# A change to a kernel

A Trainium2 kernel in Tile. Each change is traced through the code before it is run; then its result is given, and at the end why.

## The inputs

From the reference program:

~~~python
D_MODEL = 1024
BATCH = 1
SEQ = 256
DEPTH = 2
CTX_LEN = 256
GRID_W = 64
EPS = 1e-6
ROPE_BASE = 10000.0
BLOCK = 128
A_HEADS = 4
A_QK = 32
A_V = 2 * A_QK
A_W = A_HEADS * A_V
B_HEADS = 6
B_KV = 2
B_HD = 64
WINDOW = 128
B_W = B_HEADS * B_HD
C_HEADS = 4
C_DK = 48
C_DV = 96
C_GATE_RANK = 16
C_GATE_NORM = 16.0
C_CHUNK = 64
C_W = C_HEADS * C_DV
MIX_W = A_W + B_W + C_W
A_QK_W = A_HEADS * 2 * A_QK
B_KV_W = B_KV * B_HD
C_QK_W = C_HEADS * C_DK
IN_SIZES = (A_QK_W, A_QK_W, A_W, B_W, B_KV_W, B_KV_W, C_QK_W, C_QK_W, C_W, C_W, 2 * C_GATE_RANK)
IN_W = 2 * A_QK_W + A_W + B_W + 2 * B_KV_W + 2 * C_QK_W + 2 * C_W + 2 * C_GATE_RANK
D_FF = 2816
N_EXPERTS = 8
TOP_K = 2
D_FF_EXPERT = 3584
kernel_name = 'hybrid_diffattn_swa_gla_moe_prefix_trunk'
_drawn_inputs = setup_inputs
def setup_inputs(seed: int = 0) -> dict:
    key = jax.random.key(seed)
    ks = jax.random.split(key, 26)
    f32 = jnp.float32
    n_dense = (DEPTH + 1) // 2
    n_moe = DEPTH // 2
    def nrm(k, shape, fan_in, gain=1.0):
        return jax.random.normal(k, shape, f32) * (gain * fan_in ** -0.5)
    def gain(k, shape):
        return 1.0 + 0.05 * jax.random.normal(k, shape, f32)
    return {
        'x': jax.random.normal(ks[0], (BATCH, SEQ, D_MODEL), f32),
        'c': jax.random.normal(ks[1], (BATCH, D_MODEL), f32),
        'ctx': jax.random.normal(ks[2], (BATCH, CTX_LEN, D_MODEL), f32),
        'c_ctx': jax.random.normal(ks[3], (D_MODEL,), f32),
        'norm1_g': gain(ks[4], (DEPTH, D_MODEL)),
        'norm2_g': gain(ks[5], (DEPTH, D_MODEL)),
        'ada_w': nrm(ks[6], (DEPTH, D_MODEL, 6 * D_MODEL), D_MODEL, 0.5),
        'ada_b': 0.02 * jax.random.normal(ks[7], (DEPTH, 6 * D_MODEL), f32),
        'w_in': nrm(ks[8], (DEPTH, D_MODEL, IN_W), D_MODEL),
        'w_out': nrm(ks[9], (DEPTH, MIX_W, D_MODEL), MIX_W),
        'a_lambda': 0.1 * jax.random.normal(ks[10], (DEPTH, 4, A_QK), f32),
        'a_norm_g': gain(ks[11], (DEPTH, A_V)),
        'b_sink': jax.random.normal(ks[12], (DEPTH, B_HEADS), f32),
        'c_gate_w2': nrm(ks[13], (DEPTH, 2, C_GATE_RANK, C_HEADS * C_DK), C_GATE_RANK),
        'c_gate_b': 1.0 + 0.1 * jax.random.normal(ks[14], (DEPTH, 2, C_HEADS * C_DK), f32),
        'c_norm_g': gain(ks[15], (DEPTH, C_DV)),
        'ffn_w_gate': nrm(ks[16], (n_dense, D_MODEL, D_FF), D_MODEL),
        'ffn_w_up': nrm(ks[17], (n_dense, D_MODEL, D_FF), D_MODEL),
        'ffn_w_down': nrm(ks[18], (n_dense, D_FF, D_MODEL), D_FF),
        'moe_router': nrm(ks[19], (n_moe, D_MODEL, N_EXPERTS), D_MODEL),
        'moe_w_gate': nrm(ks[20], (n_moe, N_EXPERTS, D_MODEL, D_FF_EXPERT), D_MODEL),
        'moe_w_up': nrm(ks[21], (n_moe, N_EXPERTS, D_MODEL, D_FF_EXPERT), D_MODEL),
        'moe_w_down': nrm(ks[22], (n_moe, N_EXPERTS, D_FF_EXPERT, D_MODEL), D_FF_EXPERT),
        'final_g': gain(ks[23], (D_MODEL,)),
    }
def setup_inputs(seed=0):
    import zlib
    import numpy as np
    out = dict(_drawn_inputs(seed))
    spreads = {}
    factors = {'a_lambda': 4.475, 'a_norm_g': 4.74, 'b_sink': 8.0, 'c_gate_b': 5.132, 'c_norm_g': 5.649}
    for name, (base, spread) in spreads.items():
        noise = np.random.default_rng([zlib.crc32(name.encode()), seed]).standard_normal(out[name].shape)
        drawn = base * np.exp(spread * noise) if base else spread * noise
        out[name] = jnp.asarray(drawn.astype(out[name].dtype))
    for name, factor in factors.items():
        out[name] = (out[name] * factor).astype(out[name].dtype)
    return out
~~~

## The kernel

This version passes the check below. Parts that the changes do not touch are left out, as marked.

~~~python
import itertools
import math
from contextlib import ExitStack
import numpy as np
import concourse.bass as bass
import concourse.tile as tile
from concourse import mybir
from concourse._compat import with_exitstack
F32 = mybir.dt.float32
F32R = mybir.dt.float32r
BF = mybir.dt.bfloat16
I32 = mybir.dt.int32
U32 = mybir.dt.uint32
AF = mybir.ActivationFunctionType
OP = mybir.AluOpType
# ... lines 16 to 18 left out
KD = 8
TOK = 512
DFF = 2816
NE = 8
FE = 3584
# ... lines 24 to 76 left out
class Plan:
# ... lines 78 to 82 left out
    def add(self, engine, us, f, after=(), rank=0.0, take=(), give=(), order=()):
        after = [a for a in after if a is not None] + [self.last[n] for n in order if n in self.last]
# ... lines 85 to 93 left out
    def run(self):
        ends, clock, order = {}, {}, []
# ... lines 96 to 102 left out
        while ready:
            best = None
            for i, t in ready.items():
                engine, us, f, after, rank, take, give = self.ops[i]
# ... lines 107 to 119 left out
            engine, us, f, after, rank, take, give = self.ops[i]
# ... lines 121 to 143 left out
def trunk(ctx: ExitStack, tc: tile.TileContext, A, out, dbg=None):
# ... lines 145 to 150 left out
    ring = ctx.enter_context(tc.tile_pool(name="ring", bufs=1))
# ... lines 152 to 154 left out
    k2 = phase.enter_context(tc.tile_pool(name="k2", bufs=1))
    def P2(nm="big"):
        return ps.tile([128, 2, 512], F32, name=nm, tag="big", bufs=2)
    def P1(shape=(128, 512), nm="sm"):
        return ps.tile(list(shape), F32, name=nm, tag="sm", bufs=4)
    def KT(shape=(128, 512), dt=F32, nm="t"):
        return longs.tile(list(shape), dt, name=nm, tag="long", bufs=24)
    def K2(shape=(128, 512), dt=F32, nm="t"):
        return k2.tile(list(shape), dt, name=nm, tag="work", bufs=10)
# ... lines 164 to 176 left out
    tt = nc.vector.tensor_tensor
    ts = nc.vector.tensor_scalar
    stt = nc.vector.scalar_tensor_tensor
    mm = nc.tensor.matmul
# ... lines 181 to 192 left out
    ident = C("ident")
# ... lines 194 to 199 left out
        return ring.tile([128, 2048], F32, name="raw", tag="raw", bufs=2)[:, :nk * cols].rearrange("p (k f) -> p k f", k=nk)
    def rsqrt_steps(get, scale, nm):
        w = []
        def begin():
            dst, src = get()
# ... lines 205 to 217 left out
    def rsqrt(dst, src, scale, nm, between=None):
# ... lines 219 to 234 left out
    def start():
# ... lines 236 to 249 left out
        def turned(i, h):
            w[i, h] = P1(nm="xtp")
            for k in range(4):
                nc.tensor.transpose(w[i, h][:, k * 128:(k + 1) * 128], w["x"][:, i, (h * 4 + k) * 128:(h * 4 + k + 1) * 128], ident)
# ... lines 254 to 295 left out
    def rsqrt_ops(get, scale, nm, after, rank, give=()):
# ... lines 297 to 300 left out
    def parts(make, n, after, rank, take=(), give=(), order=()):
# ... lines 302 to 311 left out
    class Weights:
        def __init__(self, load, us, nk, n, rank, views, pieces=None, rings=("hi", "lo"), after=(), load_rank=None):
# ... lines 314 to 317 left out
            for k in range(nk):
# ... lines 319 to 324 left out
                first = h if k == 0 else first
# ... lines 326 to 331 left out
    def ada(l, b0, nb, rings, rank, after=()):
        w = {"raw": []}
        n = nb * 128
        per = KD // len(rings)
# ... lines 336 to 345 left out
        def products(i):
# ... lines 347 to 354 left out
        def turned():
            w["pt"] = P1((128, nb, 4, 32), nm="adat")
            for m in range(nb):
                nc.tensor.transpose(w["pt"][:, m].rearrange("p g c -> p (g c)"), w["rows"][:, m * 128:(m + 1) * 128], ident)
        def sums():
            o = mods[l][:, b0:b0 + nb, :]
            nc.vector.tensor_reduce(o, w["pt"][:, :, :, 0:2].rearrange("p m g s -> p m s g"), axis=AX.X, op=OP.add)
# ... lines 362 to 377 left out
    def split(dst_hi, dst_lo, src, pieces=1):
# ... lines 379 to 384 left out
    def squares(k, t0, t1, after, rank, place=None):
        n = t1 - t0
        if k == 0:
            def first():
# ... lines 389 to 452 left out
    def norm_mod(l, sec_sc, g, sec_sh, after, rank, lead=None):
        a = consts.tile([128, KD, 2], F32, name=f"a{sec_sc}_{l}")
        t, tiles, shared = {}, {}, {}
# ... lines 456 to 461 left out
        def places():
            for x in ("hi", "lo"):
                t[x] = k16.tile([128, KD, 512], F32R, name="h" + x, tag="b16", bufs=2)
        one = len(after) == 1
        last = None
        for half, before in enumerate(after):
# ... lines 468 to 476 left out
            if half == 0:
                first = add("none", 0.0, places, [b], rank, ["b16", "b16"])
# ... lines 479 to 490 left out
        hi = ring.tile([128, 2048], F32R, name="whi", tag="hi", bufs=2)[:, :n].rearrange("p (k f) -> p k f", k=shape[1])
# ... lines 492 to 496 left out
        raw = wraw(4, cols)
# ... lines 498 to 504 left out
        mm(o, lh, rh, start=start, stop=False)
        mm(o, lh, rl, start=False, stop=False)
        mm(o, ll, rh, start=False, stop=stop)
    def gated(l, kk, p, halves):
        for half in halves:
            s = slice(half * 256, half * 256 + 256)
            stt(xT[:, kk, s], p[:, s], mods[l][:, 16 + kk, 1 - half:2 - half], xT[:, kk, s], op0=OP.mult, op1=OP.add)
# ... lines 512 to 555 left out
    def new_hl():
        wh = ring.tile([128, 2048], F32R, name="whi", tag="hi", bufs=2)
        wl = ring.tile([128, 2048], F32R, name="wlo", tag="lo", bufs=2)
        return wh, wl
    def accumulators(kinds):
# ... lines 561 to 569 left out
        take, give, mate, first = [], [], [], False
        for j, x in enumerate(kinds):
            first = x == "big" and not first
# ... lines 573 to 576 left out
    def group(weights, n_out, one, us, rank, take, korder=False, needs=lambda j, kk: ()):
        last, base = {}, 0
        for w in weights:
            todo = [(j, k) for j in range(n_out) for k in range(len(w.ready))]
# ... lines 581 to 595 left out
    def group_halves(weights, starts, one, ranks, take, tiles):
        last = {}
        rows = [(w, k) for w in weights for k in range(len(w.ready))]
        for half in range(2):
            for kk, (w, k) in enumerate(rows):
                todo = [j for j, t0 in enumerate(starts) if t0 < half * 256 + 256]
# ... lines 602 to 614 left out
    def weights_C(l, hk, rank, load_rank=None):
        def pieces(w, k):
            wh, wl = [v[:, k].rearrange("p (a b) -> p a b", a=8) for v in w.w]
# ... lines 618 to 642 left out
    def mixing(l, base, t, tiles, wC, started=None):
# ... lines 644 to 646 left out
        src = A["w_in"][l]
# ... lines 648 to 658 left out
        def dmajor(ws, outs, rank, korder=False):
# ... lines 660 to 664 left out
            ends = group(ws, len(outs), one, lambda j: 0.0013 * (TOK - outs[j][3]), rank, take, korder,
# ... lines 666 to 668 left out
        def tmajor(ws, nm, ts_, fin, rank):
# ... lines 670 to 675 left out
            ends = group(ws, len(ts_), one, lambda j: 0.49, rank, take, False, lambda j, kk: of_tile(kk))
# ... lines 677 to 713 left out
        def prepC(i, rank, after=()):
# ... lines 715 to 794 left out
        def step(dr, i, rank, first=False, update=True):
# ... lines 796 to 830 left out
        def outC(i, have, rank):
# ... lines 832 to 870 left out
            def turned():
                w["tp"] = P1((128, 3, 128), nm="tpC")
                tf = w["t"].rearrange("p h f -> p (h f)")
                for j in range(3):
                    nc.tensor.transpose(w["tp"][:, j, :], tf[:, j * 128:(j + 1) * 128], ident)
# ... lines 876 to 887 left out
        def groupC(rank):
            def places():
                for j in range(2):
                    mix["C", j] = k2.tile([128, 3, 512], F32R, name="mixC", tag="mixC", bufs=2)
                G["S"] = k2.tile([128, 2, 2, 96], F32, name="stC", tag="stC", bufs=1)
# ... lines 893 to 935 left out
        def high_low(o, src_, q0_, n, after, rank, give=()):
            return parts(lambda: [(*[v[:, q0_:] for v in o()], src_()[:, q0_:])], n, after, rank, ["long", "work"], give)[1]
        def new_keys(nm):
            def places():
                keys[nm] = KT(dt=F32R, nm="thi"), K2(dt=F32R, nm="tlo")
                return keys[nm]
# ... lines 942 to 969 left out
        def scores(o, b, g, qs, k, nk, more=False):
# ... lines 971 to 992 left out
        def unit(qt, i, S, S_us, after, rank, highest_, scale, final):
            nk = 256 if qt < 2 else 512
# ... lines 995 to 1007 left out
        def unitA(tq, qt, hh, first, i, rank):
# ... lines 1009 to 1018 left out
            def difference():
                e, nk = u["e"], u["nk"]
# ... lines 1021 to 1081 left out
        def finA(tq, rank):
# ... lines 1083 to 1099 left out
            def spread():
                w["pr"] = P1(nm="rbA")
                for i, qt in enumerate(qts):
                    for j in range(2):
                        mm(w["pr"][64 * j:64 * j + 64, qt * 128:(qt + 1) * 128], w["r"][:, i, j:j + 1].to_broadcast([128, 64]),
                           ident, start=True, stop=True)
# ... lines 1106 to 1108 left out
            def places():
                mix["A", tq] = KT(dt=F32R, nm="thi"), K2(dt=F32R, nm="tlo")
                return mix["A", tq]
# ... lines 1112 to 1119 left out
        def out_C(m, rank, have):
            def load():
                outs[m // 2] = k2.tile([128, 3, 256], F32, name="oCw", tag="sp", bufs=2)
# ... lines 1123 to 1127 left out
            def products(k):
# ... lines 1129 to 1141 left out
        outs = {}
        R = base
# ... lines 1144 to 1178 left out
        R = base + 600
# ... lines 1180 to 1184 left out
        units = []
# ... lines 1186 to 1204 left out
    def out_proj(l, base, mix, done, end, squares_place=None):
        last = l == 1
        q0 = 256 if last else 0
        src = A["w_out"][l]
# ... lines 1209 to 1227 left out
        R = base + 5200
# ... lines 1229 to 1233 left out
        for c in range(2):
            R = base + 5200 + 100 * c
            halves = [slice(q0, TOK)] if last or c == 0 else [slice(0, 256), slice(256, TOK)]
            for h, s in enumerate(halves):
                packed = len(halves) == 2
                at, take, give, mate = accumulators(["sm"] * 2 if packed else ["sm"] * 4 if last and c == 1 else ["big"] * 4)
                ends = {}
                order = [(m, g) for m in range(4) for g in range(2)]
                if packed and h == 1:
                    order = [(m, g) for x in range(2) for g in range(2) for m in (x, x + 2)]
                pe = None
                for m, g in order:
                    def product(m=m, g=g, c=c, s=s, at=at, packed=packed):
                        p = at(m // 2)[:, m % 2 * 256:m % 2 * 256 + 256] if packed else at(m)[:, s]
                        w = wB[c] if g else wA
                        ms = m * 128 if g else c * 512 + m * 128
                        for k, x in enumerate(groups[g]):
                            ph, pl_ = mix[x]
                            mm3(p, w.w[0][:, k, ms:ms + 128], w.w[1][:, k, ms:ms + 128], ph[:, s], pl_[:, s], g + k == 0, g * k == 2)
# ... lines 1253 to 1282 left out
    def ffn(base, t, tiles, first_rank):
# ... lines 1284 to 1292 left out
        for g in range(2):
            f0 = g * 1408
            H = []
            ready = []
            for ci, (c0, cn) in enumerate(((0, 512), (512, 512), (1024, 384))):
                R = base + 1000 * g + 100 * ci
                n = cn // 128
                gu = []
                for i, w_ in enumerate((wg, wu)):
                    if (g, ci, i) == (0, 0, 0):
# ... lines 1303 to 1315 left out
                        ends = group_halves(ws, [0] * 4, one, (R, R + 1), take, tiles)
                    else:
                        ws = weights(w_, [(f0 + c0, cn)], R + 10 * i)
                        at, take, give, mate = accumulators((["sm"] * 4 if (g, ci, i) == (0, 0, 1) else ["big", "big", "sm", "sm"])[:n])
                        ends, prev = {}, None
                        for hk in range(2):
                            for m in range(n):
# ... lines 1323 to 1327 left out
                                prev = ends[m] = add("PE", 2.6, lambda w=ws[hk], m=m, hk=hk, at=at: chunk_product(w, m, hk, at),
                                                     after, R + 10 * i, take[m] if new else (), ws[hk].rings if end else (),
                                                     ["big"] if new and "big" in take[m] else ())
                    read += list(ends.values())
                    gu.append((at, give, ends))
                (at_g, give_g, ends_g), (at_u, give_u, ends_u) = gu
                prev = [None, None]
                for m in range(n):
                    w = {}
                    def gate(m=m, w=w, at=at_g):
                        w["sg"] = K2(nm="fsg")
                        act(w["sg"], at(m), AF.Silu)
                    def make(w=w):
                        w["h"] = KT(dt=F32R, nm="fhh"), KT(dt=F32R, nm="fhl")
                        return [(*w["h"], w["sg"])]
                    a = silu = prev[0] = add("ACT", 0.52, gate, [ends_g[m], prev[0]], R + 12, ["work"], give_g[m])
                    a = prev[1] = add("DVE", 0.62, lambda m=m, w=w, at=at_u: tt(w["sg"], w["sg"], at(m), op=OP.mult),
                                      [a, ends_u[m], prev[1]], R + 12, (), give_u[m])
                    ready.append(parts(make, 512, [a], R + 12, ["long", "long"], ["work"])[1])
                    H.append(w)
                for x in range(2):
                    if fill:
                        ada(*fill.pop(0), ["mixC", "mixC"], R + 12 + x, read[-1:])
# ... lines 1351 to 1354 left out
            for c in range(2):
                R = base + 1000 * g + 400 + 100 * c
# ... lines 1357 to 1360 left out
                for h, s in enumerate([slice(0, 256), slice(256, TOK)] if final else [slice(0, TOK)]):
                    at, take, give, mate = accumulators(["sm"] * 2 if final else ["big", "big", "sm", "sm"])
                    prev, ends, pe = {}, {}, None
                    order = [(i, m) for m in range(4) for i in range(3)] if final else [(i, m) for i in range(3) for m in range(4)]
                    if final and h == 1:
                        order = [(i, m) for x in range(2) for i in range(3) for m in (x, x + 2)]
                    for i, m in order:
                        def product(i=i, m=m, w=ws[i], at=at, s=s, final=final, H=H, k0=k0s[i]):
                            p = at(m // 2)[:, m % 2 * 256:m % 2 * 256 + 256] if final else at(m)
                            ms = slice(m * 128, m * 128 + 128)
                            for k in range(len(w.ready)):
                                hh, hl = H[k0 + k]["h"]
                                mm3(p, w.w[0][:, k, ms], w.w[1][:, k, ms], hh[:, s], hl[:, s], i + k == 0,
                                    i == 2 and k == len(w.ready) - 1)
                        kn = len(ws[i].ready)
                        after = [*ws[i].ready, *ready[k0s[i]:k0s[i] + kn], ends.get(m)]
                        new = m not in ends
                        tk = (take[m // 2] if m % 2 == 0 else ()) if final else take[m]
                        finish = m == 3 and (h == 1 or not final)
                        after.append(pe)
                        pe = ends[m] = prev[i, m] = add("PE", 0.0013 * (s.stop - s.start) * kn, product, after, R + h * 50,
                                                   tk if new else (), ws[i].rings if finish else (),
                                                   ["big"] if new and "big" in tk else ())
                    used += list(ends.values())
                    before = None
                    for m in range(4):
                        kk = c * 4 + m
                        def onto(m=m, kk=kk, at=at, final=final, h=h):
                            for x in ((h,) if final else range(2)):
                                v = slice(x * 256, x * 256 + 256)
# ... lines 1391 to 1393 left out
                        e = ends[m // 2 * 2 + 1 if final else mate[m]]
                        before = add("DVE", 0.0016 * (s.stop - s.start), onto, [ends[m], e, before, mod[0, 40 + kk]], R + 3, (), gv)
                        if g == 1:
                            q = squares(kk, s.start, s.stop, [before, silu], R + 4)
                            for x in range(2):
                                if s.start < x * 256 + 256 and s.stop > x * 256:
                                    sums[x].append(q)
                if fill:
                    ada(*fill.pop(0), ["mixC", "mixC"], R + 12, read[-1:])
# ... lines 1403 to 1406 left out
    before = [have_x[0]]
    wC = []
    for k in range(0, KD, 2):
        before = ada(0, k, 2, ["long"] * 4, k - 10, before)
        before = ada(0, 8 + k, 2, ["long"] * 4, k - 9, before)
        if k % 4 == 0:
            wC.append(weights_C(0, k // 4, 0.005 + k / 100, k - 9))
    t, tiles = norm_mod(0, 1, g1g[0], 0, [have_x], 0)
    mix, done, end = mixing(0, 0, t, tiles, wC)
    sums = out_proj(0, 0, mix, done, end)
    t, tiles = norm_mod(0, 4, g2g[0], 3, sums, 52, 49)
    sums = ffn(6000, t, tiles, 52.005)
    t, tiles = norm_mod(1, 1, g1g[1], 0, sums, 7505, 7502)
    wC = [weights_C(1, hk, 7505.005 + 0.04 * hk, 8100) for hk in range(2)]
    outs = [("qC", 0, 0, 0), ("kC", 0, 256, 0), ("kC", 1, 384, 0), ("qC", 1, 128, 256)]
    at, take, give, mate = accumulators(["big"] * 4)
    def first_products(j, kk, w, k, s):
        o = outs[j][2]
        mm3(at(j)[:, s], w.w[0][:, k, o:o + 128], w.w[1][:, k, o:o + 128], t["hi"][:, kk, s], t["lo"][:, kk, s],
            kk == 0, kk == KD - 1)
    ends = group_halves(wC, [o[3] for o in outs], first_products, (8110, 8111), take, tiles)
# ... lines 1428 to 1434 stand in the diff
        return n < len(todo) and todo[n][1] == 0 and todo[n][0] % 2 == 0
    def expert(e):
        return [A[n][0, bass.ds(e, 1)].rearrange("o d f -> (o d) f") for n in wnames]
    def parts_in(w, c, j):
        return [w[j][hk * 512:(hk + 1) * 512, c * 512:c * 512 + 512] for hk in range(2)]
# ... lines 1440 to 1473 stand in the diff
        return ring.tile([128, 2048], F32, name="mraw", tag="raw", bufs=2).rearrange("p (k f) -> p k f", k=4)
    places = []
    splits = [0]
    parts = {}
    def new_parts():
        n = splits[0] % 3
        splits[0] += 1
        t = [mo.tile([128, 2048], F32R, name="mhi", tag="hi", bufs=1) if n == 2 else
# ... lines 1482 to 1488 left out
    def prepare(i, hi=(0, 2), lo=(0, 2), n=2):
        if i >= len(slots):
            return
        if i not in parts:
            parts[i] = new_parts()
        raw, c = home[i], 4 // n
        for j in range(n):
            for k in range(c * j, c * j + c, 1 if isinstance(raw, list) else c):
                v = slice(k, k + (1 if isinstance(raw, list) else c))
                h, l = [t[:, v] for t in parts[i]]
                w = raw[k][:, None] if isinstance(raw, list) else raw[:, v]
                if j in range(*hi):
                    copy_act(h, w)
                if j in range(*lo):
# ... lines 1503 to 1509 stand in the diff
        places.extend([t[:, 0], t[:, 1]])
    def early(i):
        if i in (5, 6):
            load([KT(nm="early") for _ in range(4)], i)
            return
        if i > 3:
            places.append(ring_raw())
        load(places[i] if i < 4 else places[-1], i)
    R = 15400
# ... lines 1519 to 1525 left out
    for j in range(4):
        x = add("ACT", 0.52, lambda j=j: prepare(0, (j, j + 1), (0, 0), 4), [x, *done["w_out"].ready], R + j, ["hi", "lo"] if j == 0 else ())
        if j < 2:
            add("DVE", 0.6, lambda j=j: prepare(0, (4, 4), (j, j + 1), 4), [x], R + j)
    x = early_loads[1]
    for j in range(2):
        x = add("ACT", 0.52, lambda j=j: prepare(1, (j, j + 1), (0, 0), 4), [x, *done["w_out"].ready], R + 4 + j, ["hi", "lo"] if j == 0 else ())
    fgain = consts.tile([128, KD], F32)
    final = {}
    def final_load():
        final["r"] = K2((KD, 128), nm="prow")
        nc.sync.dma_start(out=final["r"], in_=A["final_g"].rearrange("(k p) -> k p", p=128))
    def final_turned():
        final["p"] = P1(nm="ppt")
        nc.tensor.transpose(final["p"][:, :KD], final["r"], ident[:KD, :KD])
    x = add("DMA", 0.45, final_load, [have_x[0]], 10300, ["work"])
    x = add("PE", 0.1, final_turned, [x], 10300, ["sm"], ["work"])
    add("DVE", 0.1, lambda: ts(fgain, final["p"][:, :KD], -0.5, None, op0=OP.mult), [x], 10300, (), ["sm"])
    by_hand = ctx.enter_context(ExitStack())
    by_hand.enter_context(tc.manual_schedule())
    plan.run()
    dump("xa1", xT)
    a2, a2_part = amul(1, 4, g2g[1], "a2_1")
    a2_part()
    phase.close()
    mo = ctx.enter_context(tc.tile_pool(name="moe", bufs=1))
    load(mo.tile([128, 4, 512], F32, name="more0"))
    sumsq["t"] = sumsq_last
    h2 = [KT(nm="h2").rearrange("p (k t c) -> p k t c", k=2, t=2) for _ in range(4)]
# ... lines 1555 to 1561 stand in the diff
    def eight(p, src):
        for k in range(KD):
            nc.tensor.transpose(p[:, k // 4, k % 4 * 128:k % 4 * 128 + 128], src(k), ident)
    def two(t):
        return t.rearrange("p (a b) -> p a b", a=2)
    fixed = {}
    def part_tile(nm, dt=F32):
        if nm in fixed:
            fixed[nm].append(fixed[nm].pop(0))
# ... lines 1571 to 1573 left out
    def tokens(t):
        px.append(P2("xtk"))
        eight(px[t], lambda k: xT[:, k, 256 + t * 128:384 + t * 128])
    def hidden_rows(t):
        ph.append(P2("h2t"))
        eight(ph[t], lambda k: h2[k // 2][:, k % 2, t])
        copy_act(two(thi[:, t, :]), ph[t])
    def hidden_low(t):
        tt(two(tlo[:, t, :]), ph[t], two(thi[:, t, :]), op=OP.subtract)
# ... lines 1583 to 1587 left out
    prepare(1, (2, 4), (0, 0), 4)
    prepare(0, (4, 4), (2, 3), 4)
    for t in range(2):
        tokens(t)
    def gap():
        residual(0)
        prepare(0, (4, 4), (3, 4), 4)
    rsqrt(*norm.for_root(), 1.0 / D, "nr", gap)
    norm.spread()
    prepare(1, (4, 4), (0, 1), 4)
    plT = P1((NE, 256), nm="lgp")
    for k in range(KD):
        norm.gained(k)
        norm.shifted(k, h2[k // 2][:, k % 2])
        mm(plT, rt[:, k, :], h2[k // 2][:, k % 2].rearrange("p t c -> p (t c)"), start=k == 0, stop=k == KD - 1)
    prepare(1, (4, 4), (1, 3), 4)
    lgT = KT(nm="lgT")[:NE, :256]
    nc.vector.tensor_copy(lgT, plT)
    pl = P1((128, 2, NE), nm="lgt")
    for t in range(2):
        nc.tensor.transpose(pl[:, t, :], lgT[:, t * 128:(t + 1) * 128], ident[:NE, :NE])
    residual(1)
    prepare(2, (0, 2), (0, 0), 4)
# ... lines 1611 to 1615 left out
    lg = mo.tile([128, 2, NE], F32, name="lg")
    nc.vector.tensor_copy(lg, pl)
    rank = mo.tile([128, 2, NE], F32, name="rank")
    cmp_, tie = [KT(nm=nm)[:, :128].rearrange("p (t a b) -> p t a b", t=2, a=NE) for nm in ("cmp", "tie")]
    elow = C("elow").bitcast(U32).rearrange("p (a b) -> p a b", a=NE)[:, None].to_broadcast([128, 2, NE, NE])
    own = lg[:, :, :, None].to_broadcast([128, 2, NE, NE])
    oth = lg[:, :, None, :].to_broadcast([128, 2, NE, NE])
    tt(cmp_, oth, own, op=OP.is_gt)
    tt(tie, oth, own, op=OP.is_ge)
    nc.vector.copy_predicated(cmp_, elow, tie)
    nc.vector.tensor_reduce(rank, cmp_, axis=AX.X, op=OP.add)
    selb = mo.tile([128, 2, NE], F32, name="selb")
    ts(selb, rank, 2.0, None, op0=OP.is_lt)
    ppos = P1((128, 2, NE), nm="ppos")
    mm(ppos[:, 0, :], C("before"), selb[:, 0, :], start=True, stop=True)
    mm(ppos[:, 1, :], C("before"), selb[:, 1, :], start=True, stop=False)
    mm(ppos[:, 1, :], onesq, selb[:, 0, :], start=False, stop=True)
    prepare(1, (4, 4), (3, 4), 4)
    pos = mo.tile([128, 2, NE], F32, name="pos")
    stt(pos, ppos, 1.0, selb, op0=OP.add, op1=OP.mult)
    OH = {}
    def one_hot(e0):
        OH[e0 // 2] = mo.tile([128, 2, 2, 128], F32R, name="OH", tag="OH", bufs=2)
        tt(OH[e0 // 2], C("iota")[:, None, None].to_broadcast([128, 2, 2, 128]),
           pos[:, :, e0:e0 + 2, None].to_broadcast([128, 2, 2, 128]), op=OP.is_equal)
    def gathering(oh, n):
        xh, xl = [[part_tile(nm, F32R)[:, :2 * n].rearrange("p (k s) -> p k s", k=2) for _ in range(4)] for nm in ("xh", "xl")]
        def piece(k, dst, src, copy):
            p = P1((128, 2, 256), nm="gth")[:, :, :n]
            for kk in range(2):
                for t in range(2):
                    mm(p[:, kk, :], src[:, t, (k + kk) * 128:(k + kk + 1) * 128], oh[t], start=t == 0, stop=t == 1)
            copy(dst[k // 2], p)
        return (xh, xl), [lambda k=k, v=v: piece(k, *v) for k in range(0, KD, 2)
# ... lines 1650 to 1653 left out
    prepare(2, (2, 4), (0, 0), 4)
    for t in range(2):
        hidden_low(t)
    sel = mo.tile([128, 2, 2, NE], F32, name="sel")
    tv = mo.tile([128, 2, 2], F32, name="tv")
    tmp = mo.tile([128, 2, 2, NE], F32, name="tmp")
    ex = mo.tile([128, 2, 2], F32, name="ex")
    comb = mo.tile([128, 2, NE], F32, name="comb")
# ... lines 1662 to 1664 left out
    def their_logits():
        for n in range(2):
            tt(tmp[:, n], sel[:, n], lg, op=OP.mult)
    def as_values():
        for n in range(2):
            nc.vector.tensor_reduce(tv[:, n, :], tmp[:, n], axis=AX.X, op=OP.add)
    def exponential():
        tt(ex[:, 1], tv[:, 1], tv[:, 0], op=OP.subtract)
# ... lines 1673 to 1680 left out
    combine = [lambda: ts(ex[:, 0], ex[:, 1], 1.0, None, op0=OP.add), lambda: nc.vector.reciprocal(ex[:, 0], ex[:, 0]),
               lambda: tt(ex[:, 1], ex[:, 1], ex[:, 0], op=OP.mult), lambda: combined(1), lambda: combined(0)]
    X = {}
    X[0], gather = pair(0)
    for f in gather[::2]:
        f()
    for f, g in zip(gather[1::2], (chosen, their_logits, as_values, exponential)):
        f()
        g()
    most = mo.tile([1, 1], mybir.dt.int32, name="most")
    def largest_count():
        pcnt = P1((1, NE), nm="pcnt")
        for t in range(2):
            mm(pcnt, ones, selb[:, t, :], start=t == 0, stop=t == 1)
        cmax = mo.tile([1, 1], F32, name="cmax")
        nc.vector.tensor_reduce(cmax, pcnt, axis=AX.X, op=OP.max)
        nc.vector.tensor_copy(most, cmax)
    rows = {}
    def row(p, v, h):
        for k in range(4):
            mm(p[:, k * 128:(k + 1) * 128], v[:, h * 4 + k].to_broadcast([128, 128]), ident, start=True, stop=True)
    def g2_row(h):
        if h == 0:
            rows["g2row"] = [KT(nm="g2row") for _ in range(2)]
        p = P1(nm="rowp")
        row(p, mods[1][:, 40:48, 0:1], h)
# ... lines 1707 to 1737 stand in the diff
            u["o"] = mo.tile([128, 256], F32R, name="ohT", tag="ohT", bufs=1)
            p = P1((128, 256), nm="ohp")
            for t in range(2):
                nc.tensor.transpose(p[:, t * 128:(t + 1) * 128], oh[t].bitcast(F32), ident)
            copy_act(u["o"], p)
        def gated(h):
            u["y", h] = part_tile("my")
            tt(u["y", h], py[h], rows["g2row"][h], op=OP.mult)
        def parts_(h):
            u["p", h] = [part_tile("gated", F32R) for _ in range(2)]
            split(*u["p", h], u["y", h])
        def back(h, t):
            p = P1(nm="sct")
            for i in range(2):
                mm(p, u["o"][:, t * 128:(t + 1) * 128], u["p", h][i], start=i == 0, stop=i == 1)
            stt(acc[t][h], p, weight[t], acc[t][h], op0=OP.mult, op1=OP.add)
        def last():
            u["y", 1] = part_tile("my")
            pieces = [slice(256 * c, 256 * c + 256) for c in range(2)]
            for c in pieces:
                tt(u["y", 1][:, c], py[1][:, c], rows["g2row"][1][:, c], op=OP.mult)
            p = [[P1(nm="sct") for t in range(2)] for h in range(2)]
            for t in range(2):
                for i in range(2):
                    mm(p[0][t], u["o"][:, t * 128:(t + 1) * 128], u["p", 0][i], start=i == 0, stop=i == 1)
                for c in pieces:
                    mm(p[1][t][:, c], u["o"][:, t * 128:(t + 1) * 128].bitcast(F32), u["y", 1][:, c], start=True, stop=True)
            return [[lambda h=h, t=t: stt(acc[t][h], p[h][t], weight[t], acc[t][h], op0=OP.mult, op1=OP.add)
                     for t in range(2)] for h in range(2)]
        return {"turned": turned, "last": last, **{(f.__name__, h): lambda f=f, h=h: f(h) for h in range(2) for f in (gated, parts_)},
                **{("back", h, t): lambda h=h, t=t: back(h, t) for h in range(2) for t in range(2)}}
    def final_norm(last=None):
        ss = mo.tile([128, 2, 2], F32, name="fss", tag="fss")
        var, rs, tmp = [mo.tile([128, 2], F32, name=nm, tag=nm) for nm in ("fvar", "frs", "ftmp")]
        y = [[part_tile("fy") for h in range(2)] for t in range(2)]
        v = acc
        before = last and last()
        p = P2("rowf")
# ... lines 1776 to 1801 left out
        begin(1)
        newton(0)
        scaled(0, 0)
        root(1)
        scaled(0, 1)
        newton(1)
        for h in range(2):
            scaled(1, h)
    later = {16 + i: [f] for i, f in enumerate(combine)}
# ... lines 1811 to 1862 stand in the diff
        if kind == "down" and h == 0 and final:
            scatter["gated", 0]()
            prepare(i + 1, (n_, n_), (n_ - 1, n_), n_)
            scatter["parts_", 0]()
        if kind == "down" and h == 1 and c == NCH - 1:
            if final:
                final_norm(scatter["last"])
            else:
                scatter["gated", 0]()
                for j, f in ((1, ("gated", 1)), (3, ("parts_", 0)), (5, ("back", 0, 0)), (6, ("back", 0, 1)),
                             (8, ("parts_", 1)), (10, ("back", 1, 0)), (11, ("back", 1, 1))):
# ... lines 1874 to 1876 left out
    with tc.If(largest > 128):
        for nm, n, dt in (("xh", 4, F32R), ("xl", 4, F32R), ("hid", 2, F32R), ("gated", 2, F32R), ("oh", 1, F32R),
# ... lines 1879 to 1883 left out
        with tc.For_i(0, NE, 1) as e:
            col = mo.tile([128, 2, 2], F32, name="col")
            for i, v in enumerate((pos, comb)):
# ... lines 1887 to 1890 left out
                ts(oh[:, t, :], C("iota"), col[:, 0, t:t + 1], None, op0=OP.is_equal)
            oh = [oh[:, t, :] for t in range(2)]
            w = expert(e)
            x, pieces = gathering(oh, 128)
            for f in pieces:
                f()
            py = [P1(nm=f"py{h}") for h in range(2)]
            def at_once(src):
                p = places[0]
# ... lines 1900 to 1915 stand in the diff
                for v in (("gated", h), ("parts_", h), ("back", h, 0), ("back", h, 1)):
                    f[v]()
        final_norm()
_INS = ["x", "c", "ctx", "c_ctx", "norm1_g", "norm2_g", "ada_w", "ada_b", "w_in", "w_out", "a_lambda", "a_norm_g",
        "b_sink", "c_gate_w2", "c_gate_b", "c_norm_g", "ffn_w_gate", "ffn_w_up", "ffn_w_down", "moe_router",
        "moe_w_gate", "moe_w_up", "moe_w_down", "final_g"]
# ... lines 1922 to 1928 stand in the diff
         for n, a in arrays.items()}
    out = nc.dram_tensor("out", (1, 256, D), F32, kind="ExternalOutput").ap()
    with tile.TileContext(nc) as tc:
        trunk(tc, A, out)
    r = run_bass_kernel_spmd(nc, [arrays], core_ids=[0])
    return r.results[0]["out"]
~~~

## The check

Each version is built for the chip and then run in the instruction-level simulator with its race detector on. The run must end, and the outputs must be finite and agree with the reference within bounds. A version can fail by a data race, a semaphore race, a deadlock, NaN or inf, wrong values, a read of memory that it has not written, or a refusal by the build. The simulator fills memory that was never written with NaN and refuses most reads of bytes that still belong to an earlier tile. Tile gives a tile its slot at its first write; tiles of one tag take their slots in the order in which the code first writes them, while other ready work may be reordered; a deadlock over slots is found when the kernel is built.

## Change 1, to the kernel above

~~~diff
--- before.py
+++ after.py
@@ -1428,7 +1428,8 @@
     mix, done, end = mixing(1, 10000, t, tiles, None, (outs, at, ends, give, mate))
     sumsq_last = consts.tile([128, 256], F32)
     out_proj(1, 10000, mix, done, end, sumsq_last)
-    NCH = FE // 512
+    CHUNKS = [(0, 1024), (1024, 1024), (2048, 1024), (3072, 512)]
+    NCH = len(CHUNKS)
     todo = [(e, c) for e in range(NE) for c in range(NCH)]
     wnames = ("moe_w_gate", "moe_w_up", "moe_w_down")
     def new_pair(n):
@@ -1440,34 +1441,49 @@
     def parts_out(w, c):
         return [w[2][c * 512:c * 512 + 512, h * 512:(h + 1) * 512] for h in range(2)]
     W = [expert(e) for e in range(NE)]
-    slots = [("gate", 0, h) for h in range(2)]
+    def pieces_of(kind, n):
+        return [(kind, n, h) for h in range(CHUNKS[todo[n][1]][1] // 256)] if n < len(todo) else []
+    slots = pieces_of("gate", 0)
     for n in range(len(todo)):
-        slots += [("up", n, h) for h in range(2)]
-        gate = [("gate", n + 1, h) for h in range(2) if n + 1 < len(todo)]
-        down_ = [("down", n, h) for h in range(2)]
+        slots += pieces_of("up", n)
+        gate, down_ = pieces_of("gate", n + 1), pieces_of("down", n)
         if n == len(todo) - 2:
             slots += gate
         elif n == len(todo) - 1:
-            slots += [("down", n - 1, h) for h in range(2)] + down_
+            slots += pieces_of("down", n - 1) + down_
         else:
             slots += down_ + gate if new_pair(n + 1) else gate + down_
+    def paired(n):
+        return n < len(todo) - 1
+    def wide(kind, n):
+        return paired(n) if kind == "down" else CHUNKS[todo[n][1]][1] == 1024
+    def units(kind, n, h):
+        if wide(kind, n):
+            return [(2 * h + j // 2, j % 2) for j in range(4)]
+        return [(j, h) if kind == "down" else (4 * h + j, 0) for j in range(4)]
     def source(kind, n, h):
         e, c = todo[n]
-        return (parts_out(W[e], c) if kind == "down" else parts_in(W[e], c, ("gate", "up").index(kind)))[h]
-    ONCE = 5
+        f, nf = CHUNKS[c]
+        if kind == "down":
+            w = W[e][2][f:f + nf]
+            return (w[h * 256:h * 256 + 256].rearrange("(p k) f -> p k f", p=128) if paired(n) else
+                    w[:, h * 512:h * 512 + 512].rearrange("(k p) f -> p k f", p=128))
+        r = 256 if nf == 1024 else 512
+        return W[e][("gate", "up").index(kind)][h * r:h * r + r, f:f + nf].rearrange("(k p) f -> p k f", p=128)
+    ONCE = (5, 6)
     count = [0]
     home = {}
     def load(raw, i=None):
         i = count[0] if i is None else i
         if i < len(slots):
-            src = source(*slots[i]).rearrange("(k p) f -> p k f", p=128)
-            if isinstance(raw, list):
-                for k, v in enumerate(raw):
-                    nc.sync.dma_start(out=v, in_=src[:, k])
+            src = source(*slots[i])
+            if isinstance(raw, list) or i + 8 >= len(slots):
+                for j in range(4):
+                    v = src[:, j // 2, j % 2 * 512:j % 2 * 512 + 512] if wide(*slots[i][:2]) else src[:, j]
+                    nc.sync.dma_start(out=raw[j] if isinstance(raw, list) else raw[:, j], in_=v)
             else:
-                for k in range(0, 4, 1 if i + 8 >= len(slots) else 4):
-                    v = slice(k, k + (1 if i + 8 >= len(slots) else 4))
-                    nc.sync.dma_start(out=raw[:, v], in_=src[:, v])
+                nk = src.shape[1]
+                nc.sync.dma_start(out=raw.rearrange("p (k x) f -> p k (x f)", k=nk), in_=src)
             home[i] = raw
         count[0] += 1
     def ring_raw():
@@ -1503,7 +1519,7 @@
                     tt(l, w, h, op=OP.subtract)
         if lo[1] == n:
             home.pop(i)
-            if i != ONCE:
+            if i not in ONCE:
                 load(raw)
     def early_places():
         t = k16.tile([128, 2, 4, 512], F32, name="early", tag="b16", bufs=2)
@@ -1555,7 +1571,7 @@
     thi = mo.tile([128, 2, D], F32R, name="thi")
     tlo = mo.tile([128, 2, D], F32R, name="tlo")
     acc = [[KT(nm="acc") for h in range(2)] for t in range(2)]
-    for i in range(2):
+    for i in range(3):
         load(mo.tile([128, 4, 512], F32, name=f"more{i + 1}"))
     onesq = mo.tile([128, 128], F32, name="onesq")
     nc.gpsimd.memset(onesq, 1.0)
@@ -1707,31 +1723,38 @@
         copy_act(rows["g2row"][h], p)
     def order(by_rows):
         return [[(i, k) for i in range(3)] for k in range(4)] if by_rows else [[(i, k) for k in range(4)] for i in range(3)]
-    def gate_up(w, x, o, hk, out, passes):
+    def gate_up(w, x, o, us, outs, passes):
         (xh, xl), (wh, wl) = x, w
-        for i, k in passes:
+        for i, j in passes:
             a, b = ((xh, wh), (xh, wl), (xl, wh))[i]
-            kk = hk * 4 + k
-            mm(out, a[kk // 2][:, kk % 2, o:o + 128], b[:, k, :], start=i + kk == 0, stop=i == 2 and kk == KD - 1)
-    def hidden(gu):
+            kk, q = us[j]
+            mm(outs[q], a[kk // 2][:, kk % 2, o:o + 128], b[:, j, :], start=i + kk == 0, stop=i == 2 and kk == KD - 1)
+    def hidden(gs, in_pairs):
         u = {"t": []}
-        def product():
-            u["s"] = sg = mo.tile([128, 512], F32, name="msg", tag="msg", bufs=1)
-            act(sg, gu[:, 0, :], AF.Silu)
-            tt(sg, sg, gu[:, 1, :], op=OP.mult)
-        def parts_():
+        def places(v):
+            return v.rearrange("p (h x k) -> p h k x", h=2, k=2) if in_pairs else v.rearrange("p (h k x) -> p h k x", h=2, k=2)
+        def gated():
+            u["s"] = mo.tile([128, 2, 512], F32, name="msg", tag="msg", bufs=1)
+            for q, g in enumerate(gs):
+                act(u["s"][:, q].rearrange("p (h k x) -> p h k x", h=2, k=2), places(g), AF.Silu)
+        def product(us):
+            for q, v in enumerate(us):
+                s = u["s"][:, q].rearrange("p (h k x) -> p h k x", h=2, k=2)
+                tt(s, s, places(v), op=OP.mult)
+        def parts_(q):
             pt = P1(nm="mtp")
             for k in range(4):
-                nc.tensor.transpose(pt[:, k * 128:(k + 1) * 128], u["s"][:, k * 128:(k + 1) * 128], ident)
+                nc.tensor.transpose(pt[:, k * 128:(k + 1) * 128], u["s"][:, q, k * 128:(k + 1) * 128], ident)
             hid_t = [part_tile("hid", F32R) for _ in range(2)]
-            u["t"] += [v.rearrange("p (k s) -> p k s", k=4) for v in hid_t]
+            u["t"].append([v.rearrange("p (k s) -> p k s", k=4) for v in hid_t])
             split(*hid_t, pt)
-        return u["t"], product, parts_
-    def down(w, c, out, th, tl, passes):
+        return u["t"], gated, product, [lambda q=q: parts_(q) for q in range(len(gs))]
+    def down(w, us, outs, t, passes, first, nk):
         wh, wl = w
-        for i, k in passes:
-            a, b = ((th, wh), (th, wl), (tl, wh))[i]
-            mm(out, a[:, k, :], b[:, k, :], start=i + c + k == 0, stop=i == 2 and c == NCH - 1 and k == 3)
+        for i, j in passes:
+            kk, q = us[j]
+            a, b = ((0, wh), (0, wl), (1, wh))[i]
+            mm(outs[q], t[kk // 4][a][:, kk % 4, :], b[:, j, :], start=first and i + kk == 0, stop=i == 2 and kk + 1 == nk)
     def scattering(oh, weight, py):
         u = {}
         def turned():
@@ -1811,52 +1834,55 @@
     later[25] = [largest_count]
     for h in range(2):
         later[12 + 2 * h] = [lambda h=h: g2_row(h)]
-    per = 6 * NCH
+    per = len(slots) // NE
     for e in range(2, NE, 2):
         later.setdefault(per * e - 20, []).append(lambda e=e: one_hot(e))
     def at(i, f):
         later.setdefault(i, []).append(f)
     gus, py, hid, within = {}, {}, {}, {}
-    near = len(slots) - 5
+    silus, products = {}, {}
     for i, (kind, n, h) in enumerate(slots):
         e, c = todo[n]
-        if kind == "gate" and h == 0:
-            gus[n] = P2("gu")
+        nq = CHUNKS[c][1] // 512
+        ends = h == 2 * nq - 1
+        if kind != "down" and h == 0:
+            p = P2(kind)
+            gus[kind] = [p[:, q, :] for q in range(nq)]
         if kind == "down" and h == 0 and c == 0:
             py[e] = [P1(nm=f"py{j}") for j in range(2)]
         final = n == len(todo) - 1
         n_ = 4 if i + 10 >= len(slots) else 2
         w = parts[i]
+        us = units(kind, n, h)
         for j, passes in enumerate(order(i + 10 >= len(slots))):
             if kind == "down":
-                down(w, c, py[e][h], *hid[n], passes)
+                down(w, us, py[e], hid[n], passes, c == 0, 2 * CHUNKS[c][1] // 256 if c == NCH - 1 else -1)
             else:
-                gate_up(w, X[e // 2], 128 * (e % 2), h, gus[n][:, ("gate", "up").index(kind), :], passes)
+                gate_up(w, X[e // 2], 128 * (e % 2), us, gus[kind], passes)
             if (i, j) in within:
                 within.pop((i, j))()
-            if i not in (near, near + 1):
-                if j == 0 and i > 0:
-                    prepare(i + 2, (0, n_), (0, 0), n_)
-                if j == 1:
-                    prepare(i + 2, (n_, n_), (0, n_ - (i == len(slots) - 3)), n_)
+            if j == 0 and i > 0:
+                prepare(i + 2, (0, n_), (0, 0), n_)
+            if j == 1:
+                prepare(i + 2, (n_, n_), (0, n_ - (i == len(slots) - 3)), n_)
         for f in later.pop(i, ()):
             f()
-        if kind == "up" and h == 1:
-            hid[n], product, turned = hidden(gus.pop(n))
-            product()
-            if i == near:
-                prepare(i + 2, (0, n_), (0, n_), n_)
+        if kind == "gate" and ends:
+            hid[n], silus[n], products[n], turned = hidden(gus["gate"], paired(n))
+        if kind == "up" and h == 0:
+            silus.pop(n)()
+        if kind == "up" and ends:
+            products.pop(n)(gus["up"])
             if not new_pair(n + 1):
-                within[{len(todo) - 2: (i + 3, 0), len(todo) - 1: (i + 1, 3)}.get(n, (i + 2, 0))] = turned
+                for q in range(nq):
+                    within[i + 2 + q, 0] = turned[q]
             else:
                 X[(e + 1) // 2], gather = pair(e + 1)
-                for f in gather[:4] + [turned] + gather[4:6]:
+                for f in gather[:4] + turned + gather[4:6]:
                     f()
                 later[i + 1] = gather[6:] + later.get(i + 1, [])
         if i == len(slots) - 3:
             nc.scalar.preload_act_table_set("natural_log_exp_and_others")
-        if i == near + 1:
-            prepare(i + 2, (0, n_), (0, n_), n_)
         if kind == "up" and h == 0 and c == NCH - 2:
             scatter = scattering([OH[e // 2][:, t, e % 2, :] for t in range(2)], [comb[:, t, e:e + 1] for t in range(2)], py[e])
             scatter["turned"]()
@@ -1900,16 +1926,18 @@
                 places.append(places.pop(0))
                 nc.sync.dma_start(out=p, in_=src.rearrange("(k p) f -> p k f", p=128))
                 return halves(p)
-            for c in range(NCH):
+            for c in range(FE // 512):
                 gu = P2("gu")
                 for j in range(2):
                     for h, src in enumerate(parts_in(w, c, j)):
-                        gate_up(at_once(src), x, 0, h, gu[:, j, :], sum(order(False), []))
-                t, product, turned = hidden(gu)
-                product()
-                turned()
+                        gate_up(at_once(src), x, 0, [(4 * h + k, 0) for k in range(4)], [gu[:, j, :]], sum(order(False), []))
+                t, gated, product, turned = hidden([gu[:, 0, :]], False)
+                gated()
+                product([gu[:, 1, :]])
+                turned[0]()
                 for h, src in enumerate(parts_out(w, c)):
-                    down(at_once(src), c, py[h], *t, sum(order(False), []))
+                    down(at_once(src), [(k, h) for k in range(4)], py, t, sum(order(False), []), c == 0,
+                         4 if c == FE // 512 - 1 else -1)
             f = scattering(oh, [col[:, 1, t:t + 1] for t in range(2)], py)
             f["turned"]()
             for h in range(2):
@@ -1922,7 +1950,7 @@
 def kernel(**inputs):
     import concourse.bacc as bacc
     from concourse.bass_utils import run_bass_kernel_spmd
-    nc = bacc.Bacc("TRN2", target_bir_lowering=False, num_devices=1)
+    nc = bacc.Bacc("TRN2", target_bir_lowering=False, num_devices=1, dynamic_dma_scratch_size=4096)
     arrays = {f"in_{n}": np.ascontiguousarray(inputs[n]) for n in _INS}
     arrays["in_consts"] = CARR
     A = {n[3:]: nc.dram_tensor(n, a.shape, mybir.dt.from_np(a.dtype), kind="ExternalInput").ap()
~~~

### Trace

1. Hunks in order.
 - `CHUNKS` of 1024, 1024, 1024, 512 columns; `NCH` = 4.
 - `pieces_of`, `paired`, `wide`, `units`, `source`: slot list and weight views.
 - `ONCE` = (5, 6); `load` reshapes `raw`.
 - Four `more` tiles instead of three (mo pool, 8 KiB each).
 - `gate_up`, `hidden`, `down`: PSUM targets `outs[q]`, `msg` [128,2,512], hidden split per q.
 - Main loop: gate and up each take a `P2` (tag big); the `near` cases go.
 - Runtime fallback: new call forms.
 - `dynamic_dma_scratch_size=4096`.

2. Slot counts. Per expert, gate is 4+4+4+2 = 14, and up and down the same: 42, total 336. `per = len(slots) // NE` = 42, equal to the old 6*7. The list begins gate0 0-3, up0 4-7, gate1 8-11, down0 12-15. It ends gate31 326-327, up31 328-329, down30 330-333, down31 334-335. `pieces_of("gate", 32)` is guarded by `n < len(todo)`.

3. Do the weight views match the contraction? Wide gate: r = 256, view "(k p) f" is [128,2,1024], and `raw` viewed "p (k x) f -> p k (x f)" puts row h*256+128k+p, half x, in raw[:, 2k+x]. `units` gives j to (2h+j//2, j%2), so kk runs 0..7 over h = 0..3 and q is the column half. Narrow gate (c = 3): r = 512, kk = 4h+j, q = 0, so x is 1. Both match.

4. Paired down. "(p k) f" makes raw[p, 2k+x] hold row h*256+2p+k, half x. The hidden side must hold that same row at partition p of block kk = 2h+k. `places(g)` splits columns as (h x k) and stores them as h k x, so block 2h'+k, position x is column q*512+h'*256+2x+k. After the transpose x is the partition and kk = 4q+2h'+k; `t[kk // 4][a][:, kk % 4, :]` selects it. At h = 3, kk is 6 and 7, inside t[1]. Chunk 31 is unpaired: `hidden` gets `paired(31)` False, `source` uses "(k p)", and units are (j, h). The two sides agree in every chunk.

5. Accumulation flags. Wide gate h = 0 runs (0,0) to q0 and (0,1) to q1, both kk = 0, each with start=True as the first matmul in its own bank. By rows, the first for each q is still i = 0, kk = 0. The Trainium skill's PSUM page says first_mm clears the whole bank's bits; each q has 512 fp32, one bank, so no partial sum is lost. Down: `first` is c == 0, so one start per py half at kk = 0. Stop needs nk = 2*512//256 = 4 at c = 3; kk reaches 3 in both paired and unpaired forms. For chunk 31, h = 0 finishes py[0] before `scatter["gated", 0]` reads it. Closed.

6. PSUM slots. Tag big has two buffers of two banks. Gate n, up n, gate n+1, up n+1 alternate. Gate n is read by `silus.pop(n)()` at up h = 0, and up n by `products` at its end, both written before gate n+1 and up n+1 are first written. At chunk 30 the list goes gate31 then up31 and the same order holds. Tag sm, up to `final_norm`: two py, plus a single transient such as mtp or rowp. At slot 12 py and rowp make three of four. The last down of an expert queues `gated` 1 at +1, while the next py is at least eight slots later.

7. Is t[1] ready when down reads it? For chunk 0, up ends at 7 and turned runs at (9,0) and (10,0), down at 12. For chunk 2, gate3 has only two pieces: if up ends at i, turned[0] is at i+2 and down h=0 at i+3. turned[1] runs at (i+3,0), after that group's matmuls; h = 0 and 1 use kk 0..3, so t[1] is first read at i+5. For chunk 30, up ends at 325, turned at 327 and 328. The silu of chunk 31 runs after slot 328's loop, so `msg` with bufs=1 is written anew after turned[1] was issued. Chunk 31: turned at 331, down at 334. For chunk 7 (up ends at 81), turned runs at once between gathers, and gate 8 starts at 84 after `gather[6:]` at 82. Closed.

8. Unwritten half of `msg`? For c = 3, gs has one entry; act, tt and transpose all touch q = 0 only. Operands are partition plus h, k, x: three free dims, fp32. tt has one PSUM input, which VectorE allows, and ScalarE may read PSUM with a step.

9. Raw buffers. Slots 5 and 6 load lists of four KT tiles; both are wide, so `src[:, j // 2, j % 2 * 512:...]` fits. `if i not in ONCE` now leaves both lists unreloaded, while a fourth `more` tile takes list 6's place, so the load stream keeps its depth. In the tail from 328, slots 328-329 and 334-335 are narrow and use `src[:, j]`; 330-333 are wide and use the split. All destinations are [128,512].

10. KT slots. Tag long has 24. Assumption: lines 1571-1573, left out, decide where `hid` lives; if it is KT, freed list 6 gives back four. Then X 8, acc 4, g2row 2, hid 4 and scatter temporaries up to 5 make 23. At 331 two hid sets overlap, but X has had its last read.

11. Weight splits. `new_parts` cycles three hi tiles, but only two lo tiles. For hi, slot i prepares i+2 while i and i+1 hold the others; the lo of i+2 takes slot i's. At i = 0, hi of slot 2 was made by hand in quarters and j == 1 adds lo. At 333 the last lo quarter is withheld, and slot 334 supplies it through `prepare(i + 1, ...)`. The old `near` exceptions only moved calls; every slot is still prepared once.

12. Later calls. `one_hot(2)` is at 64, before `pair(2)` at 81. one_hot(4) at 148 reuses OH[0] long after expert 1's last use near 83. Expert 0's scatter is built at up c = 2, slot 28, after py at 12; `ohT` for the next expert comes well past the earlier back(1,1) at +11. The table preload at 333 follows the last Silu at 328.

13. Fallback. It gives lists to `gate_up`, t = [[hi, lo]], unpaired, kk 0..3, q = h, stop at nk = 4 on chunk 6. `turned[0]()` fills t before down. Names and shapes match.

14. Space. mo grows by 8192 + 2048 = 10240 bytes. The Trainium skill gives a 16 KiB descriptor carveout; 4096 would return 12288, a net decrease of 2048. The visible DMAs issue from sync. Whether any left-out DMA needs the larger ring is not shown.

15. Forecast: no fault follows from the printed lines. The riskiest new access is the paired down read of t[1], closed by `within[i + 2 + q, 0] = turned[q]` against kk ≥ 4 first at h = 2. Remaining doubt lies in the left-out `part_tile` and the smaller scratch.

Verdict before the run: it passes the check (chance of passing: 83 in 100).

### Result

The version passed the check. It also gave the right result on a Trainium2 chip.

## Why change 1 passed

A near version deadlocked:

~~~text
DeadlockException: Deadlock detected!
Tile OH_11940 (needed by I-11941, InstTensorTensor from kernel.py::1655) is waiting for a slot of tag 'OH' (without tag= or offset=, a tile's tag is its name) of pool 'moe' (bufs=2); all of that tag's slots are held by OH_10841, OH_9774.
Tile mhi_12012 (needed by I-12014, InstActivation from kernel.py::182) is waiting for a slot of tag 'hi' of pool 'ring' (bufs=2); all of that tag's slots are held by mhi_11955, mhi_11993.
If the tiles on a line above must be live at the same time, raise bufs= for their tag or give some of them another tag.
  line 1959, in kernel: with tile.TileContext(nc) as tc:
~~~

From that version to this one:

~~~diff
--- before.py
+++ after.py
@@ -1835,5 +1835,5 @@
     for h in range(2):
         later[12 + 2 * h] = [lambda h=h: g2_row(h)]
-    per = 6 * NCH
+    per = len(slots) // NE
     for e in range(2, NE, 2):
         later.setdefault(per * e - 20, []).append(lambda e=e: one_hot(e))
~~~

The easiest place to break is the two-slot `OH` ring. `one_hot(e)` writes a new tile, and a pair's tile is last read when the scatter of its second expert runs `turned`, at `up`, `h == 0`, `c == NCH - 2`. By count that is slot 70 for `OH[0]` and slot 154 for `OH[1]`. With `per = len(slots) // NE` = 42, the calls fall at 64, 148 and 232. The third tile (148) comes after 70, the fourth (232) after 154, and each precedes its gather at 81, 165 and 249.

`NCH` is now 4, so the near version's `per = 6 * NCH` gives 24 where 42 slots exist per expert, because `6 * NCH` counts two pieces per kind in each chunk, while a 1024-column chunk has four. Its calls fall at 28, 76 and 124. The fourth tile, at 124, would need the slot of `OH[1]`, whose last read stands later in the code, at 154. The message has that shape: `OH_11940` waits while `OH_10841` and `OH_9774` hold both slots; likely these are `OH[3]`, `OH[2]` and `OH[1]`. The wait of `mhi_12012` is likely a consequence, since work on a blocked engine cannot free the `hi` slots. The deciding rule, a slot taken at first write and kept to the tile's last read, with each engine held to the written order by `tc.manual_schedule()`, follows from the check, the message and the code.

The trace in hindsight. The forecast was right. Step 2 decided it with `per` = 42 from 336 slots; step 12 used that value. Step 12 is false in "expert 1's last use near 83": the last read of `OH[0]` is `turned` at slot 70. It tested the calls at 64 and 148 but not the one at 232 against `OH[1]`'s last read at 154, the pair that the near version breaks. The other counts tested agree: slots 326 to 335 at the end, turned at 327 and 328 for chunk 30, 10240 bytes of growth against 12288 returned. Step 10 rested on an assumption about left-out `part_tile` lines, and step 14 left the smaller scratch open; the pass in the simulator and on the chip settles both for this version.

To carry over. When a change alters how many slots each work unit has, recompute every schedule constant derived from it, and test each timed allocation of a ring tag, the last included, against the last read of the tile whose slot it takes.
